# A change to a kernel

A Trainium2 kernel in Tile for eight cores. Each change is traced through the code before it is run; then its result is given, and at the end why.

## The inputs

From the reference program:

~~~python
D_MODEL = 2048
BATCH = 1
SEQ = 512
DEPTH = 1
D_MIX = D_MODEL
D_LRU = D_MIX // 2
N_LRU_BLOCKS = 16
LRU_BLOCK = D_LRU // N_LRU_BLOCKS
CONV_WIDTH = 4
LRU_C = 8.0
D_ATT = D_MIX - D_LRU
ATT_HEAD_DIM = 128
N_ATT_HEADS = D_ATT // ATT_HEAD_DIM
Q_BLOCK = 128
D_FF = 4 * D_MODEL
N_MOD = 6
EPS = 1e-6
D_IN_PROJ = 2 * D_LRU + 3 * D_ATT + N_ATT_HEADS
kernel_name = "hymba_rglru_fox_sandwich_adaln"
_drawn_inputs = setup_float32
def setup_float32(seed: int = 0) -> dict:
    key = jax.random.key(0)
    ks = jax.random.split(key, 24)
    L, D = DEPTH, D_MODEL
    nrm = jax.random.normal
    def gain(k, n):
        return 1.0 + 0.05 * nrm(k, (L, n), jnp.float32)
    a0 = jax.random.uniform(ks[12], (L, D_LRU), jnp.float32, minval=0.9, maxval=0.999)
    return {
        "x": nrm(ks[0], (BATCH, SEQ, D), jnp.float32),
        "c": nrm(ks[1], (BATCH, D), jnp.float32),
        "w_ada": 0.5 * nrm(ks[2], (L, D, N_MOD * D), jnp.float32) * D ** -0.5,
        "b_ada": 0.01 * nrm(ks[3], (L, N_MOD * D), jnp.float32),
        "g_pre_mix": gain(ks[4], D),
        "g_post_mix": gain(ks[5], D),
        "g_pre_mlp": gain(ks[6], D),
        "g_post_mlp": gain(ks[7], D),
        "w_in": nrm(ks[8], (L, D, D_IN_PROJ), jnp.float32) * D ** -0.5,
        "conv_w": nrm(ks[9], (L, CONV_WIDTH, D_LRU), jnp.float32) * CONV_WIDTH ** -0.5,
        "conv_b": 0.01 * nrm(ks[10], (L, D_LRU), jnp.float32),
        "w_rg": nrm(ks[11], (L, N_LRU_BLOCKS, LRU_BLOCK, LRU_BLOCK), jnp.float32) * LRU_BLOCK ** -0.5,
        "b_rg": 0.01 * nrm(ks[13], (L, D_LRU), jnp.float32),
        "w_ig": nrm(ks[14], (L, N_LRU_BLOCKS, LRU_BLOCK, LRU_BLOCK), jnp.float32) * LRU_BLOCK ** -0.5,
        "b_ig": 0.01 * nrm(ks[15], (L, D_LRU), jnp.float32),
        "lru_lambda": jnp.log(a0) - jnp.log1p(-a0),
        "b_forget": jax.random.uniform(ks[16], (L, N_ATT_HEADS), jnp.float32, minval=1.0, maxval=4.0),
        "g_lru_out": gain(ks[17], D_LRU),
        "g_att_out": gain(ks[18], D_ATT),
        "w_out": nrm(ks[19], (L, D_MIX, D), jnp.float32) * D_MIX ** -0.5,
        "w_ff1": nrm(ks[20], (L, D, D_FF), jnp.float32) * D ** -0.5,
        "w_ff2": nrm(ks[21], (L, D_FF, D), jnp.float32) * D_FF ** -0.5,
    }
def setup_float32(seed=0):
    import zlib
    import numpy as np
    out = dict(_drawn_inputs(seed))
    spreads = {}
    factors = {'b_ada': 3.546,
     'g_pre_mix': 3.179,
     'g_post_mix': 3.594,
     'g_pre_mlp': 3.634,
     'g_post_mlp': 3.89,
     'conv_b': 8.0,
     'b_rg': 57.955,
     'b_ig': 48.554,
     'g_lru_out': 5.506,
     'g_att_out': 5.555}
    for name, (base, spread) in spreads.items():
        noise = np.random.default_rng([zlib.crc32(name.encode()), seed]).standard_normal(out[name].shape)
        drawn = base * np.exp(spread * noise) if base else spread * noise
        out[name] = __import__('jax').numpy.asarray(drawn.astype(out[name].dtype))
    for name, factor in factors.items():
        out[name] = (out[name] * factor).astype(out[name].dtype)
    return out
def setup_inputs():
    return {k: jnp.asarray(v).astype(jnp.bfloat16) for k, v in setup_float32(0).items()}
~~~

## The kernel

This version passes the check below. Parts that the changes do not touch are left out, as marked.

~~~python
import random
import numpy as np
import ml_dtypes
from concourse import mybir
import concourse.bass as bass
AF = mybir.ActivationFunctionType
ALU = mybir.AluOpType
BF = mybir.dt.bfloat16
F32 = mybir.dt.float32
AX = ("core_a", "core_b", "hbm")
NBF = ml_dtypes.bfloat16
EPS = 1e-6
D = 2048
AXX = mybir.AxisListType.X
def input_shard_spec():
    ch = (None, AX)
    return {
        "conv_w": (None, None, AX),
        "conv_b": ch, "b_rg": ch, "b_ig": ch, "lru_lambda": ch,
        "g_lru_out": ch, "g_att_out": ch,
        "w_rg": (None, AX, None, None), "w_ig": (None, AX, None, None),
        "c": (None, AX), "w_ada": (None, AX, None),
        "w_ff1": (None, None, AX), "w_ff2": (None, AX, None),
    }
def _consts():
    p = np.arange(128)
    ident = np.eye(128, dtype=np.float32)
    mask = np.where(p[None, :] > p[:, None], -1e30, 0.0).astype(np.float32)
    sel = np.zeros((128, 64), np.float32)
    sel[p, p % 16] = 1.0
    sel[p, 48 + p % 16] = 1.0
    ones = np.ones((128, 1), np.float32)
    upper = (p[:, None] <= p[None, 0:64]).astype(np.float32)
    gsel = (p[:, None] % 16 == p[None, :] % 16).astype(np.float32)
    return np.concatenate([ident, mask, sel, ones, upper, gsel], axis=1).astype(NBF)
LOOK = 0.4
TRIES = 150
SPREAD = 1.0
FILL = 0.43
TICK = 4.096
SHIFT = 9.57 % TICK
NEED = 1.9
HEAD = 14.0
WARM = (4.0, 95.0)
class _Sched:
    def __init__(self, nbanks):
        self.ops, self.nbanks = [], nbanks
    def op(self, eng, dur, fn, r=(), w=(), lat=0.0, alloc=None, pr=0.0, hard=False, dma=0.0, depth=0, cw=1.0):
        self.ops.append(dict(eng=eng, dur=dur if isinstance(dur, tuple) else (dur,) * len(eng), fn=fn, r=list(r), w=list(w), lat=lat, alloc=alloc, pr=pr, hard=hard, dma=dma, depth=depth, cw=cw, i=len(self.ops)))
    def run(self, banks, keep_warm):
        ops = self.ops
        lw, rd = {}, {}
        for o in ops:
            preds = {}
            for k in o["r"]:
                if k in lw:
                    preds[lw[k]] = None if k[0] == "@" else True
            for k in o["w"]:
                if k in lw and k[0] != "@":
                    preds[lw[k]] = True
                for q in rd.get(k, ()):
                    preds.setdefault(q, False)
            preds.pop(o["i"], None)
            for k in o["r"]:
                rd.setdefault(k, []).append(o["i"])
            for k in o["w"]:
                lw[k] = o["i"]
                rd[k] = []
            o["preds"] = preds
            o["succs"] = []
            o["psk"] = [k[1] for k in o["r"] if k[0] == "ps" and o["eng"] in ("A", "V", "AV")]
        lastS = None
        for o in ops:
            if o["eng"] == "S":
                if lastS is not None:
                    o["preds"].setdefault(lastS, None)
                lastS = o["i"]
        for o in ops:
            for p in o["preds"]:
                ops[p]["succs"].append(o["i"])
        users = {}
        for o in ops:
            for k in set(o["r"]) | set(o["w"]):
                if isinstance(k, tuple) and k[0] == "ps":
                    users.setdefault(k[1], set()).add(o["i"])
        hop = self.hop
        for o in reversed(ops):
            o["bl"] = min(o["dur"]) + o["lat"] + max([max(0.0, hop(o, ops[q])) + ops[q]["bl"] for q in o["succs"] if ops[q]["eng"] != "S" or o["eng"] == "S" or ops[q]["hard"]] or [0.0])
        best = None
        for seed in range(TRIES):
            r = self.attempt(seed, users)
            if r and (best is None or r[0] < best[0]):
                best = r
        _, order, bank_of = best
        self.B = {n: banks[b] for n, b in bank_of.items()}
        for o, e, st, fill in order:
            o["e"], o["st"] = e, st
            if fill:
                keep_warm(banks[fill[0]], fill[1])
            o["fn"](e) if len(o["eng"]) > 1 else o["fn"]()
    @staticmethod
    def hop(p, o):
        t = o["preds"][p["i"]]
        if t is None:
            return -p["lat"]
        if p["eng"] == "S":
            return 0.05
        return (0.25 if p["eng"] == "P" and o["eng"] != "P" else 0.0 if p["eng"] == "P" else 0.1)
    def attempt(self, seed, users):
# ... lines 110 to 113 left out
        free = {e: 0.0 for e in "PAVGS"}
        dma_free, sems = 0.0, []
        bank_free = [0.0] * self.nbanks
        bank_owner = [None] * self.nbanks
# ... lines 118 to 125 left out
        for o in ops:
            o["pl"] = o["bl"] + o["pr"] + (rng.gauss(0.0, SPREAD) if seed else 0.0)
        avail = [o for o in ops if not o["preds"]]
        for o in avail:
            o["rt"] = 0.0
        order = []
        while avail:
            best = None
            hi = {}
            for o in avail:
                for e in o["eng"]:
                    hi.setdefault(e, []).append((max(free[e], o["rt"]), o["pl"]))
            for o in avail:
                for n, e in enumerate(o["eng"]):
                    st = max(free[e], o["rt"])
                    if o["depth"] and len(sems) >= o["depth"]:
                        st = max(st, sems[-o["depth"]])
                    if len(o["eng"]) == 1:
                        for h, hb in hi[e]:
                            if hb > o["pl"] + 1.0 and st < h < st + LOOK and st + o["dur"][n] > h + 0.1:
                                st = h
# ... lines 147 to 187 left out
            if e == "S" and o["depth"]:
# ... lines 189 to 191 left out
                o["end"] = dma_free + 0.92
                sems.append(o["end"])
            elif e == "G" and o["dma"]:
                ds = max(st + 1.15, dma_free)
# ... lines 196 to 219 left out
def kernel(tc, ins, outs):
    nc = tc.nc
    v, s, g, te, sp = nc.vector, nc.scalar, nc.gpsimd, nc.tensor, nc.sync
    G8 = [list(range(8))]
    out = outs[0]
    cbn = _consts()
    cb_d = nc.inline_tensor(cbn, name="const_bf")
    Q = _Sched(8)
    op = Q.op
    B = lambda n: Q.B[n]
    ps = lambda n: ("ps", n)
    def mm(n):
        return max(0.03, n * 0.000512)
    def da(n, psum=False, ptr=0):
        return n / 1200 + (0.05 if psum else 0.093) + 0.093 * ptr
    def dv(n, x=1, ptr=0):
        return n / 960 / x + 0.065 + 0.059 * ptr
    def act_set(i):
        s.add_instruction(mybir.InstLoadActFuncSet(name=nc.get_next_instruction_name(), act_func_set_id=i, ins=[], outs=[]))
    def dep(a, b):
        tc.add_manual_dep(a.ins, b.ins.name, mybir.DependencyInfo(mybir.DependencyClass.Sync, mybir.DependencyReason.DATA), reason="load pacing")
    wq = []
    def wload(o, i, depth=4):
        d = sp.dma_start(out=o, in_=i)
        if len(wq) >= depth:
            dep(d, wq[-depth])
        wq.append(d)
        return d
    with tc.sbuf_pool(name="sb", bufs=1) as pool, tc.psum_pool(name="ps", bufs=1) as psum, tc.manual_schedule():
        T = {}
        shapes = {}
        def sb(shape, dt, name, tag=None):
            return pool.tile(shape, dt, name=name, tag=tag or name, bufs=1)
        def lazy(name, shape, dt, tag):
            shapes[name] = (shape, dt, tag)
        def L(name):
            if name not in T:
                sh, dt, tag = shapes[name]
                T[name] = pool.tile(sh, dt, name=name, tag=tag, bufs=1)
            return T[name]
        banks = [psum.tile([128, 512], F32, name=f"bank{i}", tag=f"bank{i}") for i in range(8)]
# ... lines 261 to 291 left out
        def wload_on(q, o, i, depth=4):
            d = q.dma_start(out=o, in_=i)
            if len(wq) >= depth:
                dep(d, wq[-depth])
            wq.append(d)
            return d
# ... lines 298 to 305 left out
        ident, mask, sel, onescol = cb[:, 0:128], cb[:, 128:256], cb[:, 256:320], cb[:, 320:321]
# ... lines 307 to 334 left out
        LAT = 1.9
        def ada_load(dst, c0, col, n, fake=0, depth=4):
            for i in range(n):
                op("S", 0.8, depth=depth, fn=(lambda: None) if i < fake else lambda i=i: wload(L(dst)[:, :, col + 512 * i:col + 512 * i + 512], wada[:, :, c0 + 512 * i:c0 + 512 * i + 512], depth), w=[(dst, col // 512 + i)], lat=LAT)
        def win_load(dst, sec, key, depth=4, ks=(0, 4, 8, 12), gate=None, gkey=None):
            for k in ks:
                def f(k=k):
                    d = wload((L("wv")[:, k:k + 4, 0:128] if dst is None else win[:, dst, k:k + 4, :]), wi[:, k:k + 4, sec, bass.ds(pid, 1), :].rearrange("p k r c -> p k (r c)"), depth)
                    if gate and k == ks[0]:
                        dep(d, T[gate])
                op("S", 0.73, depth=depth, fn=f, r=[gkey] if gkey and k == ks[0] else [], w=[(key, k)], lat=LAT)
# ... lines 346 to 359 left out
            win_load(3, 3, "wk")
            win_load(2, 2, "wq")
            xr8 = ins["x"][0].rearrange("(t r i) (g c) -> r i g t c", t=4, r=8, g=8)
            def xrow(j):
                sp.dma_start(out=xres[16 * j:16 * j + 16, :, :], in_=xr8[bass.ds(pid, 1), :, j].rearrange("r i t c -> (r i) t c"))
            def mixed(i):
                if i < 4:
                    wload(L("ada2")[:, :, 512 * i:512 * i + 512], wada[:, :, 4096 + 512 * i:4608 + 512 * i])
                else:
                    h, n = divmod(i - 4, 2)
                    wload(wout[:, h, 1024 * n:1024 * n + 1024], wo[:, h, bass.ds(pid, 1), 1024 * n:1024 * n + 1024].rearrange("p r n -> p (r n)"))
                xrow(i)
            for i in range(8):
                op("S", 0.89, depth=4, fn=lambda i=i: mixed(i), w=[("ada2", i) if i < 4 else ("wo", (i - 4) // 2, i % 2), ("xres", i)], lat=LAT)
            ada_load("ada2", 6144, 2048, 8)
        ss = sb([64, 2], F32, "ss")
        rstd = sb([64, 1], F32, "rstd")
        cs = sb([128, 2], F32, "cs")
        cact = sb([128, 2], BF, "cact")
        dgr = sb([64, 64], BF, "dgr")
        def x_stat():
            xr = lambda a, b: xown[:, 0, a:b]
            op("A", da(1024) + 0.09, lambda: s.activation(snd[0][0:64, 0:1152], xr(0, 1152), AF.Square, accum_out=ss[:, 0:1]), r=["x"], w=["ss0", "jk0"])
            def st():
                v.tensor_tensor_reduce(snd[1][0:64, 0:896], xr(1152, 2048), xr(1152, 2048), 1.0, 0.0, ALU.mult, ALU.add, ss[:, 1:2])
                v.tensor_scalar(ss[:, 1:2], ss[:, 1:2], 1.0 / D, EPS, ALU.mult, ALU.add)
            op("V", dv(1024) + 0.1, st, r=["x"], w=["ss1", "jk1"])
            def rs():
                s.activation(rstd[:], ss[:, 0:1], AF.Ln, scale=1.0 / D, bias=ss[:, 1:2])
                s.activation(rstd[:], rstd[:], AF.Exp, scale=-0.5)
            op("A", 0.5, rs, r=["ss0", "ss1", "tbl"], w=["rstd"])
            op("V", 0.15, lambda: v.tensor_scalar(dgr[:], ident[0:64, 0:64], rstd[:], None, ALU.mult), r=["rstd", "cb"], w=["dgr"])
            for c in range(4):
                def tr(c=c):
                    for i in range(4):
                        k = 4 * c + i
                        te.matmul(B(f"tp{c}")[:, i * 64:i * 64 + 64], xown[:, 0, k * 128:(k + 1) * 128], dgr[:], start=True, stop=True)
                op("P", 4 * 0.06, tr, r=["dgr", "x", "big1"], w=[ps(f"tp{c}")], alloc=f"tp{c}")
                op("AV", (da(256, True), dv(256)), lambda e, c=c: (s.copy if e == "A" else v.tensor_copy)(hloc[:, 4 * c:4 * c + 4, :], B(f"tp{c}")[:, 0:256].rearrange("p (k n) -> p k n", k=4)), r=[ps(f"tp{c}"), "big1"], w=[("hl", c)])
        def TS(t):
            return slice(t * 128, (t + 1) * 128)
        def silu():
            s.activation(cs[:], craw[:], AF.Exp, scale=-1.0)
        op("A", 0.11, silu, w=["cs0"], lat=3.0)
        def silu2():
            v.tensor_scalar(cs[:], cs[:], 1.0, None, ALU.add)
            v.reciprocal(cs[:], cs[:])
            v.tensor_tensor(cact[:], craw[:], cs[:], ALU.mult)
        op("V", 0.4, silu2, r=["cs0"], w=["cact"])
        x_stat()
        op("G", 2.0, lambda: None, w=["bfg"], lat=1.9)
        op("G", 4.0, lambda: None, w=["prow2", "prow1"], lat=3.0)
        pc = sb([128, 64], F32, "pc")
        b8 = sb([128, 96], F32, "b8")
        op("P", 0.1, lambda: te.transpose(B("bT")[:].bitcast(BF)[:, 0:96], brow[:], ident[0:96, 0:96]), r=["prow1"], w=[ps("bT")], alloc="bT")
        op("V", 0.2, lambda: v.tensor_scalar(b8[:], B("bT")[:].bitcast(BF)[:, 0:96], 0.125, None, ALU.mult), r=[ps("bT")], w=["b8"])
        for z in range(2):
            zs = slice(32 * z, 32 * z + 32)
            op("P", 0.1, lambda z=z, zs=zs: te.transpose(B(f"pT{z}")[:].bitcast(BF)[:, 0:32], prow[zs, :], ident[zs, zs]), r=["prow2" if z else "prow1"], w=[ps(f"pT{z}")], alloc=f"pT{z}")
            op("V", 0.13, lambda z=z, zs=zs: v.tensor_copy(pc[:, zs], B(f"pT{z}")[:].bitcast(BF)[:, 0:32]), r=[ps(f"pT{z}")], w=["pc1" if z == 0 else "pc"])
        gmix, gpre2, cw, cbias = pc[:, 0:16], pc[:, 42:58], pc[:, 32:36], pc[:, 36:37]
        lam, glru, gatt = pc[:, 39:40], pc[:, 40:41], pc[:, 41:42]
        def dmas1():
            g.tensor_copy(tri[:], cb[0:64, 321:385])
            g.memset(cf[:, 0:128], 1.0)
            g.tensor_copy(cf[:, 128:256], cb[:, 385:513])
            g.tensor_copy(cf[:, 256:384], cb[:, 0:128])
            for i, n in enumerate(["w_rg", "w_ig"]):
                for b in range(2):
                    g.dma_start(out=wgate[64 * b:64 * b + 64, i, 64 * b:64 * b + 64], in_=ins[n][0, b])
            for i, n in enumerate(["g_post_mix", "g_post_mlp"]):
                g.dma_start(out=gp16[:, i, :], in_=ins[n][0].rearrange("(k p) -> k p", p=128))
        spt = sb([128, 4], F32, "spt")
        n4 = sb([128, 3], F32, "n4")
        hb = sb([128, 2], F32, "hb")
        dg = sb([128, 4, 128], BF, "dg")
        def sp1():
            s.activation(spt[:, 0:1], lam, AF.Abs)
            s.activation(spt[:, 0:1], spt[:, 0:1], AF.Exp, scale=-1.0)
            s.activation(spt[:, 0:1], spt[:, 0:1], AF.Ln, bias=1.0)
        op("A", 0.6, sp1, r=["pc", "tbl"], w=["spt"])
        def sp2():
            v.tensor_scalar(spt[:, 1:2], lam, -1.0, 0.0, ALU.mult, ALU.max)
            v.tensor_tensor(spt[:, 0:1], spt[:, 0:1], spt[:, 1:2], ALU.add)
            v.tensor_scalar(n4[:, 0:1], spt[:, 0:1], -4.0, None, ALU.mult)
            v.tensor_scalar(n4[:, 1:2], spt[:, 0:1], -8.0, None, ALU.mult)
            T["n4"] = v.tensor_scalar(n4[:, 2:3], spt[:, 0:1], 4.0, None, ALU.mult)
        op("V", 0.45, sp2, r=["spt"], w=["n4"])
        def dgs():
            v.tensor_scalar(hb[:], pc[:, 37:39], 0.5, None, ALU.mult)
            for j in range(4):
                v.tensor_scalar(dg[:, j, :], ident, cw[:, j:j + 1], None, ALU.mult)
        op("V", 0.75, dgs, r=["pc"], w=["dg"])
        all_shared = [mod1[:], mod2[:], st_l[:], *[a[:] for a in st_a], *[a[:] for a in rs1], *[a[:] for a in hrow], *[a[:] for a in modg], lfr[:], h2T[:]]
        with tc.collective(replica_groups=G8, shared_outs=all_shared, sems=34) as cc:
            sems = list(cc.sems)
            def bcast(pairs, acquire, **kw):
                sem = sems.pop(0)
                inc = 0
                for o, i in pairs:
                    inc += cc.remote_dma_broadcast_einops(o, i, remote_sem=sem, **kw)
                cc.wait_inc(sem, inc, acquire=acquire)
            def mod_cols(w, wcol, ncols, bcol, name, after=(), pr=0.0):
                nm = "mp" + name
                m = sb([128, ncols], F32, "mine" + name)
                for c in range(0, ncols, 4):
                    def f(c=c):
                        for i in range(c, c + 4):
                            for k in range(2):
                                te.matmul(B(nm)[:, i:i + 1], L(w)[:, k, (wcol + i) * 128:(wcol + i + 1) * 128], cact[:, k:k + 1], start=k == 0, stop=k == 1)
                    op("P", 8 * 0.03, cw=0.02, fn=f, r=["cact", (w, (wcol + c) // 4), "rd" + w] + list(after), w=[ps(nm)], alloc=nm if c == 0 else None, pr=pr)
                op("V", 0.1, lambda: v.tensor_tensor(m[:], B(nm)[:, 0:ncols], b8[:, bcol:bcol + ncols], ALU.add), r=[ps(nm), "b8"], w=["m" + name])
                return m
            sc1 = sb([128, 16], F32, "sc1")
            sh1 = sb([128, 16], F32, "sh1")
            wsh = sb([128, 16, 8], F32, "wsh")
            shw = sb([128, 8], F32, "shw")
            wfs = early[:, 6272:6400].rearrange("p (k c) -> p k c", k=16)
            m1 = mod_cols("ada1", 0, 32, 0, "1")
            op("G", 0.1, lambda: bcast([(mod1[:], m1[:])], [mod1[:]], repeat="R p c -> S p R c"), r=["m1"], w=["mod1", "@m1"], lat=2.2)
            def f():
                v.tensor_reduce(sc1[:], mod1[:, :, 16:32].rearrange("p r c -> p c r"), AXX, ALU.add)
                v.scalar_tensor_tensor(sc1[:], sc1[:], 1.0, gmix, ALU.add, ALU.mult)
                T["sc1"] = v.tensor_reduce(sh1[:], mod1[:, :, 0:16].rearrange("p r c -> p c r"), AXX, ALU.add)
            op("V", 0.6, f, r=["mod1", "pc1"], w=["sc1"])
            gate_t = sb([1, 2], F32, "gate_t")
            def send(c, after=None):
                def f():
                    if after:
                        dep(g.memset(gate_t[:], 0.0), T[after])
                    bcast([(hTc[c], hloc[:, 4 * c:4 * c + 4, :].rearrange("p k n -> p (k n)"))], [hTc[c]], repeat="R p f -> S p R f")
                key = [] if after is None else ["sc1" if after == "sc1" else ("hm", int(after[2:]))]
                op("G", 0.1, f, r=[("hl", c), "big1", "@h"] + (["@m1"] if c >= NC0 else []) + key, w=[("ha", c), "@h"], lat=2.95, dma=1.46)
            def modulate(k0, k1):
                for k in range(k0, k1):
                    def f(e, k=k):
                        ap = hk(k, 0, 512)
                        if e == "A":
                            i_ = s.activation(ap, ap, AF.Identity, scale=sc1[:, k:k + 1], bias=sh1[:, k:k + 1])
                        else:
                            i_ = (v if e == "V" else g).tensor_scalar(ap, ap, sc1[:, k:k + 1], sh1[:, k:k + 1], ALU.mult, ALU.add)
                        T[f"hm{k}"] = i_
                    op("AV", (da(512, False, 2), dv(512, 4, 2)), f, r=["sc1", ("ha", k // 4)], w=[("hm", k)])
            def hk(k, a, b):
                return hTc[k // 4][:, a // 64:b // 64, 64 * (k % 4):64 * (k % 4) + 64]
            def proj(sec, a, b, name, wkey):
                for kb in range(0, 16, 4):
                    def f(kb=kb):
                        for k in range(kb, kb + 4):
                            te.matmul(B(name)[:, 0:b - a], L("wv")[:, k, :] if sec is None else win[:, sec, k, :], hk(k, a, b), start=k == 0, stop=k == 15)
                    op("P", 4 * mm(b - a), f, r=[(wkey, kb), "hTr"] + [("hm", k) for k in range(kb, kb + 4)] + (["rdwv"] if sec is None else []), w=[ps(name)], alloc=name if kb == 0 else None)
            def evict(dst, src, r, w, n=512):
                op("AV", (da(n, True), dv(n)), lambda e: (s.copy if e == "A" else v.tensor_copy)(dst(), src()), r=r, w=w)
            H = [slice(0, 256), slice(256, 512)]
            xcb = sb([128, 512], BF, "xcb")
            lr = lambda i, sl: L("lru")[:, i, sl]
            def lru_conv(h):
                up, xp = "up", f"xp{h}"
                evict(lambda: upad[:, 4 + 256 * h:260 + 256 * h], lambda: B(up)[:, H[h]], [ps(up)], [("upad", h)], 256)
                def f():
                    for j in range(4):
                        te.matmul(B(xp)[:, 0:256], dg[:, j, :], upad[:, 1 + j + 256 * h:257 + j + 256 * h], start=j == 0, stop=j == 3)
                op("P", 4 * mm(256), f, r=["dg", ("upad", h)] + ([("upad", 0)] if h else []), w=[ps(xp)], alloc=xp)
                op("A", da(256, True, 1), lambda: s.activation(xcb[:, H[h]], B(xp)[:, 0:256], AF.Identity, bias=cbias), r=[ps(xp), "pc"], w=[("xcb", h)])
            def lru_gates():
                for i in range(2):
                    op("P", mm(512), lambda i=i: te.matmul(B(f"gt{i}")[:], wgate[:, i, :], xcb[:], start=True, stop=True), r=["wgate", ("xcb", 0), ("xcb", 1)], w=[ps(f"gt{i}")], alloc=f"gt{i}")
                    op("A", da(512, True, 1), lambda i=i: s.activation(lr(i, F_), B(f"gt{i}")[:], AF.Tanh, scale=0.5, bias=hb[:, i:i + 1]), r=[ps(f"gt{i}"), "dg", "tbl", "rdada1"], w=lk(i))
                op("A", da(512, False, 2), lambda: s.activation(lr(2, F_), lr(0, F_), AF.Exp, scale=n4[:, 0:1], bias=n4[:, 0:1]), r=lk(0) + ["n4"], w=lk(2))
                op("A", da(512, False, 2), lambda: s.activation(lr(3, F_), lr(0, F_), AF.Exp, scale=n4[:, 1:2], bias=n4[:, 1:2]), r=lk(0) + ["n4"], w=lk(3))
                op("A", da(512, False, 2), lambda: s.activation(lr(4, F_), lr(0, F_), AF.Tanh, scale=n4[:, 2:3], bias=n4[:, 2:3]), r=lk(0) + ["n4", "tbl"], w=lk(4))
                def f2():
                    v.tensor_scalar(lr(3, F_), lr(3, F_), 1.0, None, ALU.add)
                    v.scalar_tensor_tensor(lr(4, F_), lr(4, F_), 1e-18, lr(3, F_), ALU.max, ALU.mult)
                op("V", 0.9, f2, r=lk(3), w=lk(4) + lk(3))
                op("V", dv(512), lambda: v.scalar_tensor_tensor(lr(1, F_), lr(1, F_), 1.0, xcb[:], ALU.add, ALU.mult), r=[("xcb", 0), ("xcb", 1)], w=lk(1))
            send(0)
            send(1)
            send(2, "sc1")
            modulate(0, 8)
            send(3, "hm3")
            modulate(8, 16)
            late_loads()
            op("G", 3.5, dmas1, r=["prow2", "big1", "@h", "cbr"], w=["cf", "wgate", "gp16"], lat=2.0)
            def f():
                v.tensor_tensor(wfs[:], wf[:], sc1[:].unsqueeze(2).to_broadcast([128, 16, 8]), ALU.mult)
                v.tensor_tensor(wsh[:], wf[:], sh1[:].unsqueeze(2).to_broadcast([128, 16, 8]), ALU.mult)
                v.tensor_reduce(shw[:], wsh[:].rearrange("p k c -> p c k"), AXX, ALU.add)
            op("V", 0.7, f, r=["sc1", "wf", "big1"], w=["shw", "wfs"])
# ... lines 549 to 551 left out
            def f():
                for k in range(16):
                    te.matmul(B("fl")[0:64, 0:8], hloc[:, k, :], wfs[:, k, :], start=k == 0, stop=False)
                te.matmul(B("fl")[0:64, 0:8], ones[:, 0:64], shw[:], start=False, stop=True)
            op("P", 0.6, cw=0.25, fn=f, r=["bfg", "big1", "wfs", "shw", "cf"] + [("hl", c) for c in range(4)], w=[ps("fl")], alloc="fl")
            op("V", 0.15, lambda: v.tensor_tensor(zf[:], B("fl")[0:64, 0:8], bfg[:], ALU.add), r=[ps("fl")], w=["zf"])
            def f():
                s.activation(lf[:], zf[:], AF.Abs)
                s.activation(lf[:], lf[:], AF.Exp, scale=-1.0)
                s.activation(lf[:], lf[:], AF.Ln, bias=1.0)
# ... lines 562 to 566 left out
            def f():
                v.memset(fpre[:], 0.0)
                for u in range(7):
                    v.tensor_tensor(fpre[:, u + 1:u + 2], fpre[:, u:u + 1], lfr[:, u:u + 1], ALU.add)
# ... lines 571 to 577 left out
            F_ = slice(0, 512)
# ... lines 579 to 581 left out
            F_ = slice(0, 512)
# ... lines 583 to 590 left out
            def f():
                for t in range(4):
                    te.transpose(B("vt")[:].bitcast(BF)[:, TS(t)], vT[:, TS(t)], ident)
            op("P", 4 * mm(128), f, r=["vT", "big1"], w=[ps("vt")], alloc="vt")
# ... lines 595 to 597 left out
            def f():
                te.matmul(B("nfp")[:], ones[0:64, :], fR.rearrange("p u j -> p (u j)"), start=True, stop=True)
            op("P", 4 * mm(512), cw=0.5, fn=f, r=["fR", "cf", "big1"], w=[ps("nfp")], alloc="nfp")
# ... lines 601 to 605 left out
            def f():
                s.activation(lr(4, F_), lr(4, F_), AF.Ln, scale=0.25)
                s.activation(lr(4, F_), lr(4, F_), AF.Exp, scale=0.5)
# ... lines 609 to 613 left out
            op("P", mm(512), lambda: te.matmul(B("slp")[0:1, :], onescol, sql[:], start=True, stop=True), r=["sql"] + [("sqa", b) for b in range(4)], w=[ps("slp")], alloc="slp")
# ... lines 615 to 627 left out
            rt = lambda: L("post")[:, 2048:3072].rearrange("p (h c) -> p h c", h=2)
            x2 = lambda: L("post")[:, 0:1024].rearrange("p (t c) -> p t c", t=4)
            fT = lambda: L("post")[:, 2048:4096].bitcast(BF).rearrange("p (f c) -> p f c", f=8)
            postdep = lk(0) + lk(1) + lk(2) + lk(3) + lk(4) + ["gq", "g2"]
            def attn(b):
                n = 128 * (b + 1)
                z = b % 2
                proj(2, 128 * b, 128 * b + 128, f"qp{b}", "wq")
                op("A", da(128, True), lambda: s.activation(qT[:, TS(b)], B(f"qp{b}")[:, 0:128], AF.Copy, scale=float(128 ** -0.5)), r=[ps(f"qp{b}")], w=[("qT", b)])
                def f():
                    S = B(f"S{b}")
                    te.matmul(S[:, 0:n], qT[:, TS(b)], kT[:, 0:n], start=True, stop=False)
                    te.matmul(S[:, n - 128:n], ident, mask, start=False, stop=True)
                op("P", mm(n) + mm(128), f, r=[("qT", b), "kT"], w=[ps(f"S{b}")], alloc=f"S{b}")
                op("V", dv(n), lambda: v.tensor_tensor_reduce(Lb[z][:, 0:n], B(f"S{b}")[:, 0:n], nF()[:, 0:n], -1.0, 1e30, ALU.add, ALU.min, mx[:, b, 0:1]), r=[ps(f"S{b}"), "nF"], w=[("L", z), ("mx", b)])
                op("A", da(n, False, 2), lambda: s.activation(Pb[z][:, 0:n], Lb[z][:, 0:n], AF.Exp, scale=-1.0, bias=mx[:, b, 0:1], accum_out=mx[:, b, 1:2]), r=[("L", z)], w=[("P", z), ("mx", b)])
                def f():
                    v.reciprocal(mx[:, b, 2:3], mx[:, b, 1:2])
                    v.tensor_scalar(Pb[z][:, 0:n], Pb[z][:, 0:n], mx[:, b, 2:3], None, ALU.mult)
                op("V", 0.2 + dv(n, 4, 1), f, w=[("P", z), ("mx", b)])
                def f():
                    for i in range(b + 1):
                        te.transpose(B(f"pt{b}")[:].bitcast(BF)[:, TS(i)], Pb[z][:, TS(i)], ident)
                op("P", (b + 1) * mm(128), f, r=[("P", z)], w=[ps(f"pt{b}")], alloc=f"pt{b}")
                op("AV", (da(n, True), dv(n, 2)), lambda e: (s.copy if e == "A" else v.tensor_copy)(PTb[z][:, 0:n], B(f"pt{b}")[:].bitcast(BF)[:, 0:n]), r=[ps(f"pt{b}")], w=[("PT", z)] + ([("upad", 0), ("upad", 1)] if z else []))
                def f():
                    for i in range(b + 1):
                        te.matmul(B(f"yp{b}")[:, 0:128], vS[:, i, :], PTb[z][:, TS(i)], start=i == 0, stop=i == b)
                op("P", (b + 1) * mm(128), f, r=[("PT", z)] + [("vS", i) for i in range(b + 1)], w=[ps(f"yp{b}")], alloc=f"yp{b}")
                op("A", da(128, True), lambda: s.activation(sqa[:, TS(b)], B(f"yp{b}")[:, 0:128], AF.Square), r=[ps(f"yp{b}")], w=[("sqa", b)])
                op("V", dv(128), lambda: v.tensor_copy(ya[:, TS(b)], B(f"yp{b}")[:, 0:128]), r=[ps(f"yp{b}")], w=[("ya", b)])
                op("P", mm(128), lambda: te.matmul(B(f"sap{b}")[0:1, 0:128], onescol, sqa[:, TS(b)], start=True, stop=True), r=[("sqa", b)], w=[ps(f"sap{b}")], alloc=f"sap{b}")
                op("AV", (da(128, True), dv(128)), lambda e: (s.copy if e == "A" else v.tensor_copy)(sar(TS(b)), B(f"sap{b}")[0:1, 0:128]), r=[ps(f"sap{b}"), "st_l"], w=[("sar", b)])
                op("G", 0.1, lambda: bcast([(st_a[b][:], sar(TS(b)))], [st_a[b][:]], repeat="R i f -> S (R i) f"), r=[("sar", b)], w=[("st_a", b)], lat=2.2)
            def norm_half(h, nm, st, src, sl, r, w):
                n = sl.stop - sl.start
                gn = [glru, gatt][h]
                op("P", mm(n), cw=0.06, fn=lambda: te.matmul(B(nm)[:, 0:n], ones8[:], st, start=True, stop=True), r=[r[0]], w=[ps(nm)], alloc=nm)
                def f():
                    s.activation(rt()[:, h, sl], B(nm)[:, 0:n], AF.Ln, scale=1.0 / 1024, bias=eps[:])
                    s.activation(rt()[:, h, sl], rt()[:, h, sl], AF.Exp, scale=-0.5)
                op("A", da(n, True, 1) + da(n) + 0.15, f, r=[ps(nm), "tbl"] , w=postdep + ["rt" + nm] if nm == "rl" else ["rt" + nm])
                op("V", dv(n), lambda: v.scalar_tensor_tensor(yn[:, h, sl], src[:, sl], gn, rt()[:, h, sl], ALU.mult, ALU.mult), r=["rt" + nm, r[1], "pc"], w=[w])
            norm_half(0, "rl", st_l[:], yl, F_, ["st_l", "yl"], "yn0")
            op("V", 0.0, lambda: None, r=["yn0"], w=["postok"])
            e16 = sb([16, 2, 128], BF, "e16")
            op("V", 0.6, lambda: v.tensor_copy(e16[:].rearrange("p q (j i) -> p q j i", j=8), identf[0:16, 0:16].rearrange("p (j q) -> p q j", q=2).unsqueeze(3).to_broadcast([16, 2, 8, 16])), r=["cf"], w=["e16"])
            gtile = [sb([128, 256], F32, f"gt{i}") for i in range(2)]
            def gate_row(wcol, bcol, i, name, after=(), pr=0.0):
                m = mod_cols("ada2", wcol, 16, bcol, name, after, pr)
                gc = sb([128, 16], F32, "gc" + name)
                op("G", 0.1, lambda: bcast([(modg[i][:], m[:])], [modg[i][:]], repeat="R p c -> S p R c"), r=["m" + name], w=["modg" + name], lat=20.0 if i else 2.6)
                op("V", 0.25, lambda: v.tensor_reduce(gc[:], modg[i][:].rearrange("p r c -> p c r"), AXX, ALU.add), r=["modg" + name], w=["gc" + name])
                op("P", 0.2, lambda: te.transpose(B("mt" + name)[0:16, 0:128], gc[:], identf), r=["gc" + name, "cf"], w=[ps("mt" + name)], alloc="mt" + name, pr=pr)
                op("V", 0.2, lambda: v.tensor_tensor(grow[:], B("mt" + name)[0:16, 0:128], gp16[:, i, :], ALU.mult), r=[ps("mt" + name), "gp16"], w=["grow"])
                def f():
                    for q in range(2):
                        te.matmul(B("gr" + name)[:, TS(q)], e16[:, q, :], grow[:], start=True, stop=True)
                op("P", 0.15, cw=0.12, fn=f, r=["grow", "e16"], w=[ps("gr" + name)], alloc="gr" + name, pr=pr)
                op("V", dv(256), lambda: v.tensor_copy(gtile[i][:], B("gr" + name)[:, 0:256]), r=[ps("gr" + name)], w=["G" + name])
            gate_row(0, 32, 0, "g1")
            m2 = mod_cols("ada2", 16, 32, 48, "2")
            op("G", 0.1, lambda: bcast([(mod2[:], m2[:])], [mod2[:]], repeat="R p c -> S p R c"), r=["m2"], w=["mod2"], lat=2.5)
            mo2 = sb([128, 32], F32, "mo2")
            op("V", 0.4, lambda: v.tensor_reduce(mo2[:], mod2[:].rearrange("p r c -> p c r"), AXX, ALU.add), r=["mod2"], w=["mo2"])
            op("V", 0.1, lambda: v.scalar_tensor_tensor(mo2[:, 16:32], mo2[:, 16:32], 1.0, gpre2, ALU.add, ALU.mult), r=["pc"], w=["mo2"])
            def wout_tile(t):
                z = t % 2
                for n in range(4):
                    nm = f"po{t}{n}"
                    ns = slice(512 * n, 512 * n + 512)
                    def f(n=n, nm=nm, ns=ns):
                        for h in range(2):
                            te.matmul(B(nm)[:], yn[:, h, TS(t)], wout[:, h, ns], start=h == 0, stop=h == 1)
                    op("P", 2 * mm(512), f, r=["yn0", ("yn1", t), ("wo", 0, n // 2), ("wo", 1, n // 2)], w=[ps(nm)], alloc=nm)
                    op("AV", (da(512, True), dv(512)), lambda e, nm=nm, ns=ns: (s.copy if e == "A" else v.tensor_copy)(snd[z][:, ns], B(nm)[:]), r=[ps(nm), "jk0", "jk1"], w=[("snd", z, n)])
                op("G", 0.1, lambda: bcast([(rs1[t][:], snd[z][:])], [rs1[t][:]], rearrange="R (S i) f -> S (R i) f"), r=[("snd", z, n) for n in range(4)], w=[("rs", t)], lat=2.95, dma=1.46)
            jk = xcb
            stt = sb([128, 16], F32, "stt")
            jv = sb([128, 256], F32, "jv")
            jh = sb([128, 256], BF, "jh")
            rr = sb([128, 16], F32, "rr")
            def row_rstd(nm, col, pr=0.0):
                op("P", 0.15, cw=0.0, fn=lambda: te.matmul(B(nm)[:, 0:1], gsel, stt[:, col:col + 1], start=True, stop=True), r=[("stt", col), "cf"], w=[ps(nm)], alloc=nm, pr=pr)
                def f():
                    s.activation(rr[:, col:col + 1], B(nm)[:, 0:1], AF.Ln, scale=1.0 / D, bias=eps[:])
                    s.activation(rr[:, col:col + 1], rr[:, col:col + 1], AF.Exp, scale=-0.5)
                op("A", 0.45, f, r=[ps(nm), "tbl"], w=[("rr", col)], pr=pr)
            def reduce_rows(t, col, nm, pr=0.0):
                def f(parts):
                    for j, h in parts:
                        te.matmul(B(nm)[32 * j:32 * j + 32, 0:256], sel[:, 32 * h:32 * h + 32], rs1[t][:, 512 * j + 256 * h:512 * j + 256 * h + 256], start=h == 0, stop=h == 1, tile_position=(0, 32 * j))
                parts = [(j, h) for j in range(4) for h in range(2)]
                if col == 11:
                    op("P", 0.3, lambda: f(parts[:6]), r=[("rs", t)], w=[ps(nm)], alloc=nm, pr=pr)
                    op("P", 0.1, lambda: f(parts[6:]), r=[("rs", t, 1792)], w=[ps(nm)], pr=pr)
                else:
                    op("P", 0.37, lambda: f(parts), r=[("rs", t)], w=[ps(nm)], alloc=nm, pr=pr)
                op("A", da(256, True, 1), lambda: s.activation(jk[:, 0:256], B(nm)[:, 0:256], AF.Square, accum_out=stt[:, col:col + 1]), r=[ps(nm)], w=[("stt", col), "jk", ("xcb", 0), ("xcb", 1)], pr=pr)
                row_rstd(f"rs{col}", col, pr)
            def post_tile(t):
                Y = f"Y{t}"
                reduce_rows(t, t, Y, 50.0 * (t > 0))
                op("V", dv(256), lambda: v.tensor_tensor(x2()[:, t, :], B(Y)[:, 0:256], gtile[0][:], ALU.mult), r=[ps(Y), ("stt", t), "Gg1", "postok"], w=[("x2", t)])
                op("V", dv(256) + 0.06, lambda: v.scalar_tensor_tensor(x2()[:, t, :], x2()[:, t, :], rr[:, t:t + 1], xres[:, t, :], ALU.mult, ALU.add), r=[("rr", t)] + [("xres", j) for j in range(8)], w=[("x2", t)])
                op("A", da(256, False, 1), lambda: s.activation(jk[:, 0:256], x2()[:, t, :], AF.Square, accum_out=stt[:, 4 + t:5 + t]), r=[("x2", t)], w=[("stt", 4 + t), "jk", ("xcb", 0), ("xcb", 1)])
                row_rstd(f"r2{t}", 4 + t, 50.0 * (t > 0))
                op("A", da(256, False, 1), lambda: s.activation(jh[:], x2()[:, t, :], AF.Copy, scale=rr[:, 4 + t:5 + t]), r=[("x2", t), ("rr", 4 + t)], w=["jh"], pr=50.0 * (t > 0))
                nm = f"tq{t}"
                def f():
                    for h in range(2):
                        te.transpose(B(nm)[:].bitcast(BF)[:, TS(h)], jh[:, TS(h)], ident)
                op("P", 2 * mm(128), f, r=["jh"], w=[ps(nm)], alloc=nm, pr=50.0 * (t > 0))
                def f():
                    m2c = lambda a: mo2[:, a:a + 16].rearrange("p (g h) -> p g h", h=2).unsqueeze(3).to_broadcast([128, 8, 2, 16])
                    j4 = lambda ap: ap.rearrange("p (g h i) -> p g h i", g=8, h=2)
                    v.tensor_tensor(j4(jv[:]), B(nm)[:].bitcast(BF)[:, 0:256].rearrange("p (h g i) -> p g h i", h=2, g=8), m2c(16), ALU.mult)
                    T[f"hb2_{t}"] = v.tensor_tensor(j4(hb2[t][:]), j4(jv[:]), m2c(0), ALU.add)
                op("V", 2 * dv(256), f, r=[ps(nm), "mo2"], w=[("hb2", t), "jv"], pr=50.0 * (t > 0))
                op("G", 0.1, lambda: bcast([(hrow[t][:].rearrange("p (r f) -> p r f", r=8), hb2[t][:])], [hrow[t][:]], repeat="R p f -> S p R f"), r=[("hb2", t)], w=[("hrow", t)], lat=2.95, dma=1.46)
            op("V", 0.0, lambda: None, w=["rdwv", "wv_done"])
            for t in range(4):
                attn(t)
                norm_half(1, f"ra{t}", st_a[t][:], ya, TS(t), [("st_a", t), ("ya", t)], ("yn1", t))
                wout_tile(t)
                post_tile(t)
            op("V", 0.0, lambda: None, w=["big1", "b1free"])
            for c in range(4):
                for k in range(0, 16, 4):
                    op("S", 0.79, depth=2, fn=lambda c=c, k=k: wload(L("w1")[:, k:k + 4, c * 256:(c + 1) * 256], w1d[:, k:k + 4, c * 256:(c + 1) * 256], depth=2), r=["b1free"], w=[("w1", c, k)], lat=LAT)
            ada_load("ada2", 10240, 6144, 4, depth=2)
            h2 = [h[:].rearrange("p (r k i) -> p k r i", r=8, k=16) for h in hrow]
            rlt = dg[:].rearrange("p (a b) c -> p a (b c)", a=2)
            def ff1(t, c):
                nm = f"fz{t}{c}"
                w1 = lambda: L("w1")
                for i in range(2):
                    def f(i=i):
                        ff = 2 * c + i
                        for k in range(16):
                            te.matmul(B(nm)[:, TS(i)], w1()[:, k, ff * 128:(ff + 1) * 128], h2[t][:, k, :, :], start=k == 0, stop=k == 15)
                    op("P", 16 * mm(128), f, r=[("w1", c, k) for k in range(0, 16, 4)] + [("hrow", t)], w=[ps(nm), "peseq"], alloc=nm if i == 0 else None)
                fz = lambda: B(nm)[:, 0:256].rearrange("p (f c) -> p f c", f=2)
                dst = lambda: fT()[:, 2 * c:2 * c + 2, TS(t)]
                z = c % 2
                tmp = rlt[:, z, :].rearrange("p (f c) -> p f c", f=2)
                op("AV", (da(256, True), dv(256)), lambda e: s.activation(tmp, fz(), AF.Relu) if e == "A" else v.tensor_scalar(tmp, fz(), 0.0, None, ALU.max), r=[ps(nm)], w=[("rlt", z)])
                op("V", dv(256, 2), lambda: v.tensor_tensor(dst(), tmp, tmp, ALU.mult), r=[("rlt", z), "rtfree"], w=[("fT", t, c)])
            def late_w2():
                op("V", 0.0, lambda: None, r=[("fT", 0, 3)], w=["g2go"])
                gate_row(48, 80, 1, "g2", ["g2go"], 100.0)
                op("V", 0.0, lambda: None, w=["rdada2", "b2free"])
                def w2load(f_):
                    d = wload(L("w2")[:, f_, :], w2d[:, f_, :], depth=3)
                    if f_ == 0:
                        dep(d, T["hb2_3"])
                for f_ in range(8):
                    op("S", 1.6, depth=3, fn=lambda f_=f_: w2load(f_), r=["b2free", ("hb2", 3)], w=[("w2", f_)], lat=LAT, hard=True)
            op("V", 0.0, lambda: None, r=[("yn1", t) for t in range(4)], w=["rtfree"])
            for t in range(4):
                for c in range(4):
                    ff1(t, c)
                if t == 1:
                    late_w2()
            def ff2(t):
                z = t % 2
                cuts = [(0, 512), (512, 1024), (1024, 1536)] + ([(1536, 1792), (1792, 2048)] if t == 3 else [(1536, 2048)])
                for lo, hi in cuts:
                    nm = f"pz{t}{lo}"
                    ns = slice(lo, hi)
                    wd = hi - lo
                    for q in (0, 4):
                        def f(q=q, nm=nm, ns=ns, wd=wd):
                            for ff in range(q, q + 4):
                                te.matmul(B(nm)[:, 0:wd], fT()[:, ff, TS(t)], L("w2")[:, ff, ns], start=ff == 0, stop=ff == 7)
                        op("P", 4 * mm(wd), f, r=[("w2", ff) for ff in range(q, q + 4)] + [("fT", t, c) for c in range(4)], w=[ps(nm), "peseq"], alloc=nm if q == 0 else None)
                    op("AV", (da(wd, True), dv(wd)), lambda e, nm=nm, ns=ns, wd=wd: (s.copy if e == "A" else v.tensor_copy)(snd[z][:, ns], B(nm)[:, 0:wd]), r=[ps(nm)], w=[("snd", z, lo)] if lo == 1792 else [("snd", z, lo // 512)])
                for lo, hi in ([(0, 1792), (1792, 2048)] if t == 3 else [(0, 2048)]):
                    cs_ = slice(lo, hi)
                    op("G", 0.1, lambda cs_=cs_: bcast([(rs1[t][:, cs_], snd[z][:, cs_])], [rs1[t][:, cs_]], rearrange="R (S i) f -> S (R i) f"), r=[("snd", z, lo)] if hi - lo == 256 else [("snd", z, n) for n in range(lo // 512, -(-hi // 512))], w=[("rs", t, lo), "@rs"] + ([("rs", t)] if lo == 0 else []), lat=2.95 if t < 3 else 2.6, dma=0.365 * (hi - lo) / 512)
            def ff2_post(t):
                z = t % 2
                Y = f"Z{t}"
                reduce_rows(t, 8 + t, Y, 100.0)
                op("V", dv(256), lambda: v.tensor_tensor(Lb[z][:, 0:256], B(Y)[:, 0:256], gtile[1][:], ALU.mult), r=[ps(Y), ("stt", 8 + t), "Gg2"], w=[("L", z)], pr=100.0)
                op("V", dv(256) + 0.06, lambda: v.scalar_tensor_tensor(hb2[t][:], Lb[z][:, 0:256], rr[:, 8 + t:9 + t], x2()[:, t, :], ALU.mult, ALU.add), r=[("rr", 8 + t), ("L", z), ("x2", t)], w=[("of", t), ("hb2", t)], pr=100.0)
                for g0, gn in ([(0, 2), (2, 2), (4, 2), (6, 2)] if t == 3 else []):
                    hs = slice(256 * g0, 256 * (g0 + gn))
                    op("G", 0.1, lambda g0=g0, gn=gn, hs=hs: bcast([(hrow[t][:, hs].rearrange("p (g c) -> p g c", g=gn), hb2[t][16 * g0:16 * (g0 + gn), :].rearrange_multi_partition("(g i) c -> g i c", g=gn))], [hrow[t][:, hs]], repeat="R g i c -> S (R i) g c"), r=[("of", t)], w=[("hrow", t, g0)], lat=2.3, dma=0.183 * gn)
                    op("S", 0.2 * gn, lambda hs=hs: sp.dma_start(out=out[0, t * 128:(t + 1) * 128, hs], in_=hrow[t][:, hs]), r=[("hrow", t, g0)], w=[("out", t, g0)], lat=1.9)
                if t == 3:
                    return
                op("G", 0.1, lambda: bcast([(hrow[t][:].rearrange("p (g c) -> p g c", g=8), hb2[t][:].rearrange_multi_partition("(g i) c -> g i c", g=8))], [hrow[t][:]], repeat="R g i c -> S (R i) g c"), r=[("of", t)], w=[("hrow", t)], lat=2.95, dma=1.46)
                op("S", 1.6, lambda: sp.dma_start(out=out[0, t * 128:(t + 1) * 128, :], in_=hrow[t][:]), r=[("hrow", t)], w=[("out", t)], lat=1.9)
            for t in range(4):
                ff2(t)
                if t:
                    ff2_post(t - 1)
            ff2_post(3)
            fr = ident.unsqueeze(1).to_broadcast([128, 4, 128])
            def keep_warm(bank, cols):
                while cols >= 128:
                    n = min(4, cols // 128)
                    te.matmul(bank[:, 0:128 * n], ident, fr[:, 0:n, :], start=True, stop=True)
                    cols -= 128 * n
            Q.run(banks, keep_warm)
~~~

## The check

Each version is built for the chip and then run in the instruction-level simulator with its race detector on. The run must end, and the outputs must be finite and agree with the reference within bounds. A version can fail by a data race, a semaphore race, a deadlock, NaN or inf, wrong values, a read of memory that it has not written, or a refusal by the build. The simulator fills memory that was never written with NaN and refuses most reads of bytes that still belong to an earlier tile. Tile gives a tile its slot at its first write; tiles of one tag take their slots in the order in which the code first writes them, while other ready work may be reordered; a deadlock over slots is found when the kernel is built. The race detector takes semaphore waits and drains, with what follows from them, as order. Queue order serves between TensorE's matmuls and transposes, except in the row-tile case below; on another engine it does not order a compute instruction's write after an earlier compute instruction's read, whatever the distance. It also counts as data races, when nothing orders them, two engines on one PSUM bank and 32-partition quadrant, reads included; two matmuls from different row tiles of one tiling mode into one bank and quadrant; and two Pool instructions in which different Q7 cores both read or both write the same 16 partitions, the cores being counted from each operand's start partition. A wait on an engine's compute instruction covers its earlier compute instructions. Most reads of SBUF or PSUM bytes last written under another tensor's name are refused, padding included.

## Change 1, to the kernel above

~~~diff
--- before.py
+++ after.py
@@ -451,7 +451,7 @@
                 v.tensor_scalar(dg[:, j, :], ident, cw[:, j:j + 1], None, ALU.mult)
         op("V", 0.75, dgs, r=["pc"], w=["dg"])
         all_shared = [mod1[:], mod2[:], st_l[:], *[a[:] for a in st_a], *[a[:] for a in rs1], *[a[:] for a in hrow], *[a[:] for a in modg], lfr[:], h2T[:]]
-        with tc.collective(replica_groups=G8, shared_outs=all_shared, sems=34) as cc:
+        with tc.collective(replica_groups=G8, shared_outs=all_shared, sems=35) as cc:
             sems = list(cc.sems)
             def bcast(pairs, acquire, **kw):
                 sem = sems.pop(0)
@@ -720,7 +720,7 @@
                 parts = [(j, h) for j in range(4) for h in range(2)]
                 if col == 11:
                     op("P", 0.3, lambda: f(parts[:6]), r=[("rs", t)], w=[ps(nm)], alloc=nm, pr=pr)
-                    op("P", 0.1, lambda: f(parts[6:]), r=[("rs", t, 1792)], w=[ps(nm)], pr=pr)
+                    op("P", 0.1, lambda: f(parts[6:]), r=[("rs", t), ("rs", t, 1024), ("rs", t, 1792)], w=[ps(nm)], pr=pr)
                 else:
                     op("P", 0.37, lambda: f(parts), r=[("rs", t)], w=[ps(nm)], alloc=nm, pr=pr)
                 op("A", da(256, True, 1), lambda: s.activation(jk[:, 0:256], B(nm)[:, 0:256], AF.Square, accum_out=stt[:, col:col + 1]), r=[ps(nm)], w=[("stt", col), "jk", ("xcb", 0), ("xcb", 1)], pr=pr)
@@ -802,7 +802,7 @@
                                 te.matmul(B(nm)[:, 0:wd], fT()[:, ff, TS(t)], L("w2")[:, ff, ns], start=ff == 0, stop=ff == 7)
                         op("P", 4 * mm(wd), f, r=[("w2", ff) for ff in range(q, q + 4)] + [("fT", t, c) for c in range(4)], w=[ps(nm), "peseq"], alloc=nm if q == 0 else None)
                     op("AV", (da(wd, True), dv(wd)), lambda e, nm=nm, ns=ns, wd=wd: (s.copy if e == "A" else v.tensor_copy)(snd[z][:, ns], B(nm)[:, 0:wd]), r=[ps(nm)], w=[("snd", z, lo)] if lo == 1792 else [("snd", z, lo // 512)])
-                for lo, hi in ([(0, 1792), (1792, 2048)] if t == 3 else [(0, 2048)]):
+                for lo, hi in ([(0, 1024), (1024, 1792), (1792, 2048)] if t == 3 else [(0, 2048)]):
                     cs_ = slice(lo, hi)
                     op("G", 0.1, lambda cs_=cs_: bcast([(rs1[t][:, cs_], snd[z][:, cs_])], [rs1[t][:, cs_]], rearrange="R (S i) f -> S (R i) f"), r=[("snd", z, lo)] if hi - lo == 256 else [("snd", z, n) for n in range(lo // 512, -(-hi // 512))], w=[("rs", t, lo), "@rs"] + ([("rs", t)] if lo == 0 else []), lat=2.95 if t < 3 else 2.6, dma=0.365 * (hi - lo) / 512)
             def ff2_post(t):
~~~

### Trace

1. Hunks in order.
 - Hunk 1: `sems=34` becomes `sems=35`. It touches the pool that `sems.pop(0)` draws from.
 - Hunk 2: in `reduce_rows`, for col 11 only, the second PE op's read list becomes `("rs", t), ("rs", t, 1024), ("rs", t, 1792)`. The first PE op keeps `r=[("rs", t)]`.
 - Hunk 3: in `ff2(3)` the broadcast of `snd[1]` into `rs1[3]` goes from two pieces, (0,1792) and (1792,2048), to three: (0,1024), (1024,1792), (1792,2048).

2. Semaphores. Printed `bcast` calls before the change: mod1 1, `send` 4, `st_a` 4, modg 2, mod2 1, `wout_tile` 4, `post_tile` 4, `ff2` 3+2, `ff2_post` 3+4. That is 32. `all_shared` also lists `st_l` and `lfr`, whose sends fall in omitted lines; one each makes 34. The change adds one call, giving 35. Each piece pops its own semaphore and waits for its own increment, so no count is shared. This closes with `sems=35`.

3. Source side of the new pieces. For (0,1024), `range(0, 2)` reads `("snd",1,0)` and `("snd",1,1)`. For (1024,1792), width 768 is not 256, so `range(2, 4)` reads `("snd",1,2)` and `("snd",1,3)`. The cut (1536,1792) writes `("snd", z, lo // 512)` = `("snd",1,3)`. For (1792,2048) the key is `("snd",1,1792)`, written by its own eviction. Every source column has its writer named. Shapes follow `cs_` on both sides, and 1024 and 768 stay inside the 2048 columns.

4. Destination keys. The write list is `("rs", t, lo), "@rs"`, plus `("rs", t)` if `lo == 0`. So `("rs",3)` now means columns 0 to 1023 have arrived, `("rs",3,1024)` means 1024 to 1791, and `("rs",3,1792)` the rest. Before the change `("rs",3)` covered 0 to 1791.

5. What does each reader consume? `parts` is (0,0),(0,1),(1,0),(1,1),(2,0),(2,1),(3,0),(3,1), and a part reads `512 * j + 256 * h` onward for 256 columns.
 - First op, `parts[:6]`: trip (0,0) reads 0–255, (1,1) reads 768–1023, (2,0) reads 1024–1279, (2,1) reads 1280–1535.
 - Second op, `parts[6:]`: 1536–1791 and 1792–2047, both covered by its new keys.
 The first op therefore reads 512 columns of the middle piece while naming only `("rs", 3)`.

6. Does another edge order the first op after the middle broadcast? Its other key is its PSUM bank. "@rs" is not in its reads, and `run` makes no write-after-write edge for "@" keys. The second op waits for all pieces, but it follows the first op and cannot hold it back. No printed edge remains.

7. Can automatic tracking cover it? The functions are called in the scheduler's `order`, under `tc.manual_schedule()`. If the middle `bcast` is called first, its `acquire` of `rs1[3][:, 1024:1792]` precedes the read and PE waits. If the first op is called earlier, the read is recorded before the write and nothing makes PE wait for the new data.

8. Which comes first, measured from the end of the PE work for columns 512–1023? Eviction with the 0.25 hop and 0.48 on ScalarE, then 0.1, puts the first broadcast near +0.83. With lat 2.6 and hop 0.1, the first reduce op is ready near +3.53. Columns 1024–1535 take 2.1 on PE and 1536–1791 take 1.05, ending at +3.15; hop, eviction 0.26 and hop put the middle broadcast near +3.76. PE reaches an op boundary near +3.67, where the reduce op's `pr=100.0` outranks the remaining `ff2` matmuls. The margin is about 0.1, and parts of `attempt` are left out, so the order is likely but not certain. Noise and 150 tries could turn it.

9. Consequence if the reduce op is called first. `rs1[3]` columns 1024–1535 still hold the `wout_tile(3)` data, so no NaN arises from the read. Seven peers write those columns by remote DMA. Each peer's send can be held by that peer's own PE read, but not by this core's; the semaphore tells this core of arrival and no peer of this core's read. The Trainium skill's DMA page makes the completion semaphore the ordering an author has, and none is waited on here. The PE read and the remote writes of the same bytes are then unordered, and the sum would also take stale values.

10. Forecast. Semaphores, source keys and the second reduce op hold. The fault is the first reduce op reading columns 1024–1535 of `rs1[3]` with no edge on the middle broadcast. It bites when the scheduler places it before that broadcast, which the estimate favours narrowly. A data race with the incoming remote writes would be met ahead of wrong values at the output check. If the order falls the other way, the tracked acquire covers the read and the version passes.

Verdict before the run: it fails with a data race (chance of passing: 27 in 100).

### Result

The version failed with a data race.

~~~text
concourse.bass_interp.WorkerRaceCondition: Worker process crashed during simulation: 1 (exit code 1), 2 (exit code 1), 3 (exit code 1), 4 (exit code 1), 5 (exit code 1), 8 (exit code 1)
Worker 1 raised bass_rust.RaceCondition: Multi-core race on rs1_3_121: prior op issued by core 0, current op issued by core 7 (detected on core 0)
WRITE(rs1_3_121) without proper synchronization with prior op READ(rs1_3_121) which is core 0 PE instruction #2387, but this WRITE is only synchronized with core 0 PE instructions through #2336.
Prior Instruction I-1869 :  PE Matmult out=[dt.float32@bank7_109_set+32768:[[512, 32], [1, 256]]] in=[dt.bfloat16@rs1_3_121_set+1024:[[2048, 128], [1, 256]], dt.bfloat16@cb_141_set+256:[[513, 128], [1, 32]]] start_tensor_calc=True stop_tensor_calc=False tile_size=(128, 32) tile_position=(0, 64) ldweights=False  layer=timed_kernel
Current Instruction I-1884 :  PL RemoteDMABroadcastHostgenTriggerAnt wait:S[Activation_88]>=141 out=[dt.bfloat16@rs1_3_121_set+1024:[[2048, 128], [1, 768]]] in=[dt.bfloat16@snd1_127_set+1024:[[2048, 128], [1, 768]]] contiguous_bytes=1536 remote_sem=130 remote_sem_name=collective_29_88 local_sem_update=SyncUpdate(sync_type='semaphore', id=157, ant_name='DMAHOSTGEN2_88', update_mode='sem-add-imm', update_value=16, update_reg=None) src_stride_d=4194304 src_stride_i=262144 src_stride_j=0 dst_stride_s=4194304 dst_stride_i=262144 dst_stride_j=0 dim_i=16 dim_j=1 dst_shared=False cce=0 cce_dtype=0 rep [cut]
Prior Instruction Traceback:
File "kernel.py", line 833, in kernel
Q.run(banks, keep_warm)
File "kernel.py", line 100, in run
o["fn"](e) if len(o["eng"]) > 1 else o["fn"]()
File "kernel.py", line 722, in <lambda>
op("P", 0.3, lambda: f(parts[:6]), r=[("rs", t)], w=[ps(nm)], alloc=nm, pr=pr)
File "kernel.py", line 719, in f
te.matmul(B(nm)[32 * j:32 * j + 32, 0:256], sel[:, 32 * h:32 * h + 32], r
~~~

## Trying a fix

Steps 5 and 6 found it: core 0's PE read at column 1024, `tile_position=(0, 64)`, is part (2,0), ahead of core 7's 768-column write. A repair can move both `j == 2` parts behind `("rs", t, 1024)`; splitting at `parts[:4]` keeps the early start.

~~~diff
--- before.py
+++ after.py
@@ -720,6 +720,6 @@
                 parts = [(j, h) for j in range(4) for h in range(2)]
                 if col == 11:
-                    op("P", 0.3, lambda: f(parts[:6]), r=[("rs", t)], w=[ps(nm)], alloc=nm, pr=pr)
-                    op("P", 0.1, lambda: f(parts[6:]), r=[("rs", t), ("rs", t, 1024), ("rs", t, 1792)], w=[ps(nm)], pr=pr)
+                    op("P", 0.3, lambda: f(parts[:4]), r=[("rs", t)], w=[ps(nm)], alloc=nm, pr=pr)
+                    op("P", 0.1, lambda: f(parts[4:]), r=[("rs", t), ("rs", t, 1024), ("rs", t, 1792)], w=[ps(nm)], pr=pr)
                 else:
                     op("P", 0.37, lambda: f(parts), r=[("rs", t)], w=[ps(nm)], alloc=nm, pr=pr)
~~~

The first op now reads only columns 0 to 1023, which `("rs", 3)` covers; the second reads 1024 to 2047 behind all three keys. No key, duration or semaphore count changes, so the scheduler should choose the same order. Each quadrant's start and stop pair stays inside one op. The remaining risk is a second fault, perhaps in the remote sends, that the stopped run had not reached; it looks small. Chance of passing: 92 in 100.

The patched version passed the check.

The pass confirms that no race shows once columns 1024 to 2047 are read behind all three keys; the patched version was not run on a chip. The patch cures the fault and keeps both the three sends and the early first op. It orders slightly more than this fault needs: in the scheduler's order parts (2,0) and (2,1) also come behind the piece at 1792, which they do not read. No other printed reader needs mending.

## Why change 1 failed

The rule comes from the code and from the settled meaning of `wait_inc`: it executes nothing by itself, and of this core's reads and writes of the acquired buffer only those emitted after it wait for the count; `_Sched` obliges an order between a PE call and a Pool call only by the declared keys. Before the change `("rs",3)` covered 0–1791, and that protected the same read.

On a chip the harm is real too (not run): the sum can take the old `wout_tile(3)` rows or a mixture, since the DMA page makes the completion semaphore the proof of landing and this read waits on none.

The trace in hindsight. Step 5 decided it: six parts reach column 1535 while the key ends at 1023. Step 6 found no other edge, and step 7 named the consequence of an early call. Step 8's order rests on the left-out part of `attempt`; its sums recount (0.83, 3.53, 3.67, 3.76), and the order of the two calls in the run is the one it estimated. Step 2's 32 printed calls recount; its last two sends are a guess about omitted lines, which the build and the completed run of the patched version with `sems=35` do not contradict. In step 9, "can be held by that peer's own PE read" is not confirmed: the printed wait of the broadcast is on Activation only.

To carry over. When a transfer is cut into more pieces under hand-declared keys, recompute the columns each key now covers and compare them with every consumer's column range, not only the last consumer's. Where a count holds only accesses emitted later, a missing key lets the scheduler emit the read first.
